# A change to a kernel

A Trainium2 kernel in Tile. Each change is traced through the code before it is run; then its result is given, and at the end why.

## The inputs

From the reference program:

~~~python
D_MODEL = 2048
BATCH = 1
SEQ = 512
DEPTH = 1
N_MIXERS = 2
GRID_W = 64
N_HEADS = 16
HEAD_DIM = D_MODEL // N_HEADS
WIN_H_MAX = 8
WIN_W = 16
CONV_WIDTH = 31
D_FF = 4 * D_MODEL
N_CONV_LAYERS = (DEPTH + N_MIXERS - 1) // N_MIXERS
N_NA_LAYERS = DEPTH // N_MIXERS
NORM_EPS = 1e-5
kernel_name = "hybrid_conformer_natten_encoder"
_drawn_inputs = setup_inputs
def setup_inputs(seed: int = 0) -> dict:
    key = jax.random.key(seed)
    ks = jax.random.split(key, 24)
    def nrm(k, shape, scale):
        return jax.random.normal(k, shape, jnp.float32) * scale
    d = D_MODEL
    return {
        "x": nrm(ks[0], (BATCH, SEQ, d), 1.0),
        "norm_mix_g": 1.0 + nrm(ks[1], (DEPTH, d), 0.02),
        "norm_ffn_g": 1.0 + nrm(ks[2], (DEPTH, d), 0.02),
        "final_norm_g": 1.0 + nrm(ks[3], (d,), 0.02),
        "conv_w_pw1": nrm(ks[4], (N_CONV_LAYERS, d, 2 * d), d ** -0.5),
        "conv_b_pw1": nrm(ks[5], (N_CONV_LAYERS, 2 * d), 0.02),
        "conv_w_dw": nrm(ks[6], (N_CONV_LAYERS, CONV_WIDTH, d), CONV_WIDTH ** -0.5),
        "conv_b_dw": nrm(ks[7], (N_CONV_LAYERS, d), 0.02),
        "conv_ln_g": 1.0 + nrm(ks[8], (N_CONV_LAYERS, d), 0.02),
        "conv_ln_b": nrm(ks[9], (N_CONV_LAYERS, d), 0.02),
        "conv_w_pw2": nrm(ks[10], (N_CONV_LAYERS, d, d), d ** -0.5),
        "conv_b_pw2": nrm(ks[11], (N_CONV_LAYERS, d), 0.02),
        "na_w_qkv": nrm(ks[12], (N_NA_LAYERS, d, 3 * d), d ** -0.5),
        "na_b_qkv": nrm(ks[13], (N_NA_LAYERS, 3 * d), 0.02),
        "na_rpb": nrm(ks[14], (N_NA_LAYERS, N_HEADS, 2 * WIN_H_MAX - 1, 2 * WIN_W - 1), 0.1),
        "na_w_o": nrm(ks[15], (N_NA_LAYERS, d, d), d ** -0.5),
        "na_b_o": nrm(ks[16], (N_NA_LAYERS, d), 0.02),
        "ffn_w_up": nrm(ks[17], (DEPTH, d, D_FF), d ** -0.5),
        "ffn_w_down": nrm(ks[18], (DEPTH, D_FF, d), D_FF ** -0.5),
    }
def setup_inputs(seed=0):
    import zlib
    import numpy as np
    out = dict(_drawn_inputs(seed))
    spreads = {}
    factors = {'norm_mix_g': 4.394,
     'norm_ffn_g': 3.32,
     'final_norm_g': 8.683,
     'conv_b_pw1': 4.394,
     'conv_ln_g': 4.199,
     'conv_ln_b': 4.88,
     'conv_b_pw2': 3.203,
     'conv_b_dw': 7.13}
    for name, (base, spread) in spreads.items():
        noise = np.random.default_rng([zlib.crc32(name.encode()), seed]).standard_normal(out[name].shape)
        drawn = base * np.exp(spread * noise) if base else spread * noise
        out[name] = __import__('jax').numpy.asarray(drawn.astype(out[name].dtype))
    for name, factor in factors.items():
        out[name] = (out[name] * factor).astype(out[name].dtype)
    return out
~~~

## The kernel

This version passes the check below.

~~~python
from contextlib import ExitStack
import concourse.bass as bass
import concourse.tile as tile
from concourse import mybir
from concourse.masks import make_identity
from concourse._compat import with_exitstack
F32 = mybir.dt.float32
F32R = mybir.dt.float32r
AF = mybir.ActivationFunctionType
ALU = mybir.AluOpType
PSUM = bass.MemoryType.PSUM
P = 128
T = 512
D = 2048
DFF = 8192
NK = D // P
CW = 31
HALF = CW // 2
UW = T + CW - 1
EPS = 1e-5
C_GMIX, C_GFFN, C_GFIN, C_BA, C_BG, C_BDW, C_LNG, C_LNB, C_BPW2 = (16 * i for i in range(9))
HT = T // 2
EDGE = HT + 16
POOL_TAPS = [5] * 14 + [10]
LAST_POOL, LAST_PE = (4, 4), (4, 14)
PE_TAPS = max(LAST_PE)
PRE = 2
PRO_PIECES = 2
SHIFT_FROM = 4
WARM = 16
FF_CHUNK = 1024
FIN_POOL = (3, 7)
@with_exitstack
def conformer_layer(ctx: ExitStack, tc: tile.TileContext, xT, vecs, wdw, w1, w2, wup, wdn, outT):
    nc = tc.nc
    const = ctx.enter_context(tc.tile_pool(name="const", bufs=1))
    acts = ctx.enter_context(tc.tile_pool(name="acts", bufs=1))
    wpool = ctx.enter_context(tc.tile_pool(name="wpool", bufs=4))
    pp = ctx.enter_context(tc.tile_pool(name="pp", bufs=4, space=PSUM))
    vec = const.tile([P, 144], F32, name="vec")
    wd = const.tile([P, NK, CW], F32, name="wd")
    ones = const.tile([P, P], F32, name="ones")
    nc.vector.memset(ones, 1.0)
    ident = const.tile([P, P], F32, name="ident")
    make_identity(nc, ident)
    tiny = const.tile([P, 1], F32, name="tiny")
    nc.scalar.activation(out=tiny, in_=ones[:, 0:1], func=AF.Sigmoid)
    nmean = const.tile([P, P], F32, name="nmean")
    nc.vector.memset(nmean, -1.0 / P)
    mhalf = const.tile([P, 4], F32, name="mhalf")
    nc.vector.memset(mhalf, -0.5)
    def col(base, k):
        return vec[:, base + k : base + k + 1]
    pieces = []
    w1v = w1.rearrange("(k p) (s c) -> p s k c", p=P, s=2)
    for j in range(NK):
        for k in range(0, NK, 4):
            pieces.append((w1v[:, :, k : k + 4, j * P : (j + 1) * P], [P, 2, 4, P]))
    n_p1 = len(pieces)
    def wide(w, r0, c0):
        pieces.append((w[r0 : r0 + 2 * P, c0 : c0 + 512].rearrange("(k p) c -> p k c", p=P), [P, 2, 512]))
    for g in range(4):
        for k in range(0, NK, 2):
            wide(w2, k * P, g * 512)
    for c in range(DFF // FF_CHUNK):
        for g in range(FF_CHUNK // 512):
            for k in range(0, NK, 2):
                wide(wup, k * P, c * FF_CHUNK + g * 512)
        for g in range(4):
            for k in range(0, FF_CHUNK // P, 2):
                wide(wdn, c * FF_CHUNK + k * P, g * 512)
    raws, prepped = {}, {}
    state = {"raw": 0, "prep": 0}
    def fetch(upto):
        while state["raw"] < min(upto, len(pieces)):
            i = state["raw"]
            src, shape = pieces[i]
            r = wpool.tile(shape, F32, tag="wr", name=f"wr{i}")
            if len(shape) == 4:
                for s in range(2):
                    nc.sync.dma_start(out=r[:, s], in_=src[:, s])
            else:
                nc.sync.dma_start(out=r, in_=src)
            raws[i] = r
            state["raw"] += 1
    def prep(upto):
        fetch(upto + 2)
        while state["prep"] < min(upto, len(pieces)):
            i = state["prep"]
            shape = pieces[i][1]
            r = raws.pop(i)
            hi = wpool.tile(shape, F32R, tag="wh", name=f"wh{i}")
            lo = wpool.tile(shape, F32R, tag="wl", name=f"wl{i}")
            eng = nc.gpsimd if PRO_PIECES <= i < n_p1 + 2 else nc.vector
            for sl in (slice(0, 1), slice(1, 2)) if i == 0 else (slice(0, 2),):
                nc.scalar.copy(out=hi[:, sl], in_=r[:, sl])
                eng.tensor_tensor(out=lo[:, sl], in0=r[:, sl], in1=hi[:, sl].bitcast(F32), op=ALU.subtract)
            prepped[i] = (hi, lo)
            state["prep"] += 1
    def mm3(out, wh, wl, xh, xl, start, stop, **kw):
        nc.tensor.matmul(out, lhsT=wh, rhs=xh, start=start, stop=False, **kw)
        nc.tensor.matmul(out, lhsT=wh, rhs=xl, start=False, stop=False, **kw)
        nc.tensor.matmul(out, lhsT=wl, rhs=xh, start=False, stop=stop, **kw)
    def bank(tag, name):
        return pp.tile([P, T], F32, tag=tag, name=name)
    def spread(r, name, pool, out=None):
        n = r.shape[1]
        dg = pool.tile([P, n, P], F32, tag=f"diag{n}", name=f"dg_{name}", bufs=1)
        nc.vector.tensor_tensor(
            out=dg,
            in0=ident[:, None, :].to_broadcast([P, n, P]),
            in1=r[:, :, None].to_broadcast([P, n, P]),
            op=ALU.mult,
        )
        if out is None:
            out = bank("x", f"sp_{name}")[:, 0 : n * P]
        nc.tensor.matmul(out, lhsT=ones, rhs=dg.rearrange("p a b -> p (a b)"), start=True, stop=True)
        return out
    def colsum(b, c0, parts, t0, n, first, last):
        for i, part in enumerate(parts):
            for t in range(n):
                nc.tensor.matmul(
                    b[:, c0 + t : c0 + t + 1],
                    lhsT=part[:, t0 + t * P : t0 + (t + 1) * P],
                    rhs=ones[:, 0:1],
                    start=first and i == 0 and t == 0,
                    stop=last and i == len(parts) - 1,
                    skip_group_check=True,
                )
    def rms_scale(parts, name, pool, t0=0, n=4):
        b = bank("x", f"cs_{name}")
        colsum(b, 0, parts, t0, n, True, True)
        ms = pool.tile([P, n], F32, tag=f"ms{n}", name=f"ms_{name}", bufs=2)
        nc.vector.tensor_scalar(out=ms, in0=b[:, 0:n], scalar1=1.0 / D, scalar2=EPS, op0=ALU.mult, op1=ALU.add)
        r = pool.tile([P, n], F32, tag=f"rr{n}", name=f"rr_{name}", bufs=2)
        nc.gpsimd.tensor_tensor(out=r, in0=ms, in1=mhalf[:, 0:n], op=ALU.pow)
        return spread(r, name, pool)
    p1 = ExitStack()
    ph1 = p1.enter_context(tc.tile_pool(name="ph1", bufs=2, reuse_waits="tile"))
    warm = bank("x", "warm")
    for _ in range(WARM):
        nc.tensor.matmul(warm[:, 0:P], lhsT=ones, rhs=ones, start=True, stop=True)
    xg = [ph1.tile([P, 4, T], F32, tag=f"v{g}", name=f"x{g}", bufs=1) for g in range(4)]
    def load_x(k, n):
        nc.sync.dma_start(
            out=xg[k // 4][:, k % 4 : k % 4 + n, :],
            in_=xT[k * P : (k + n) * P].rearrange("(k p) t -> p k t", p=P),
        )
    nc.scalar.dma_start(out=vec, in_=vecs)
    load_x(0, 1)
    fetch(1)
    load_x(1, 1)
    load_x(2, 2)
    load_x(4, 2)
    fetch(2)
    load_x(6, 2)
    load_x(8, 4)
    fetch(3)
    load_x(12, 4)
    fetch(4)
    nc.sync.dma_start(out=wd, in_=wdw)
    ubuf = [ph1.tile([P, UW], F32, tag=f"u{i}", name=f"u{i}", bufs=1) for i in range(3)]
    for u in ubuf:
        nc.gpsimd.memset(u[:, 0:HALF], 0.0)
        nc.gpsimd.memset(u[:, HALF + T : UW], 0.0)
    def x_of(k):
        return xg[k // 4][:, k % 4, :]
    def split_scaled(pool, tag, name, src, g):
        hi = pool.tile([P, T], F32R, tag=tag[0], name=f"{name}h", bufs=1)
        lo = pool.tile([P, T], F32R, tag=tag[1], name=f"{name}l", bufs=1)
        nc.scalar.activation(out=hi, in_=src, func=AF.Copy, scale=g)
        nc.vector.scalar_tensor_tensor(
            out=lo, in0=src, scalar=g, in1=hi.bitcast(F32), op0=ALU.mult, op1=ALU.subtract
        )
        return hi, lo
    ah, al = [None] * NK, [None] * NK
    ssp = bank("x", "ssx")
    ss = ph1.tile([P, T], F32, tag="S", name="ss", bufs=1)
    for k in range(NK):
        if k % 4 == 0:
            prep(k // 4 + 1)
        ah[k], al[k] = split_scaled(acts, (f"a{2 * k}", f"a{2 * k + 1}"), f"hx{k}", x_of(k), col(C_GMIX, k))
    for k in range(NK):
        sq = ph1.tile([P, T], F32, tag="sq", name=f"sqx{k}")
        if k % 2:
            nc.gpsimd.tensor_mul(out=sq, in0=x_of(k), in1=x_of(k))
        else:
            nc.scalar.activation(out=sq, in_=x_of(k), func=AF.Square)
        if k == 0:
            nc.vector.tensor_copy(out=ssp, in_=sq)
        else:
            nc.vector.tensor_add(out=ss if k == NK - 1 else ssp, in0=sq, in1=ssp)
    def pw1(j, t0=0, n=T, more=False):
        pa, pg = bank("mm", f"pa{j}_{t0}")[:, 0:n], bank("mm", f"pg{j}_{t0}")[:, 0:n]
        for k in range(0, NK, 4):
            i = 4 * j + k // 4
            prep(min(i + 4, n_p1))
            wh, wl = prepped[i] if more else prepped.pop(i)
            for kk in range(4):
                xh, xl = ah[k + kk][:, t0 : t0 + n], al[k + kk][:, t0 : t0 + n]
                for s, b in ((0, pa), (1, pg)):
                    mm3(b, wh[:, s, kk], wl[:, s, kk], xh, xl, k + kk == 0, k + kk == NK - 1)
        return pa, pg
    vg = [None] * 4
    box = {}
    def glu(j, pa, pg, t0=0):
        n = pa.shape[1]
        tg = ph1.tile([P, T], F32, tag="tg", name=f"tg{j}_{t0}", bufs=1)[:, 0:n]
        if j < PRE:
            nc.vector.tensor_mul(out=tg, in0=pg, in1=box["rmix"])
            pg = tg
        nc.scalar.activation(out=tg, in_=pg, func=AF.Sigmoid, bias=col(C_BG, j))
        if j == NK - 1 and t0:
            nc.scalar.activation(out=tiny, in_=tg[:, 0:1], func=AF.Silu)
        if j < PRE:
            ta = ph1.tile([P, T], F32, tag="ta", name=f"ta{j}", bufs=1)
            nc.vector.tensor_mul(out=ta, in0=pa, in1=box["rmix"])
            pa = ta
        nc.vector.scalar_tensor_tensor(
            out=ubuf[j % 3][:, HALF + t0 : HALF + t0 + n],
            in0=pa,
            scalar=col(C_BA, j),
            in1=tg,
            op0=ALU.add,
            op1=ALU.mult,
        )
    def conv(j, npool, npe=0, t0=0, n=T):
        u = ubuf[j % 3][:, t0 : t0 + n + CW - 1]
        pc = box["nkt"][:, t0 : t0 + n] if j >= SHIFT_FROM else None
        for c in range(npool):
            pm = ph1.tile([P, T], F32, tag="pm", name=f"pm{j}_{t0}_{c}", bufs=3)[:, 0:n]
            if c == 0:
                nc.scalar.activation(
                    out=pm, in_=u[:, 0:n], func=AF.Identity, scale=wd[:, j, 0:1], bias=col(C_BDW, j)
                )
            else:
                nc.scalar.activation(out=pm, in_=u[:, c : c + n], func=AF.Copy, scale=wd[:, j, c : c + 1])
            if pc is None:
                pc = pm
            else:
                pn = ph1.tile([P, T], F32, tag="pc", name=f"pc{j}_{t0}_{c}")[:, 0:n]
                nc.gpsimd.tensor_add(out=pn, in0=pc, in1=pm)
                pc = pn
        if npe:
            acce = bank("mm", f"acce{t0}")[:, 0:n]
            for i in range(npe):
                c = CW - 1 - i
                nc.tensor.matmul(acce, lhsT=box["dgw"][:, i], rhs=u[:, c : c + n], start=i == 0, stop=i == npe - 1)
        vt = ph1.tile([P, T], F32, tag="vt", name=f"vt{j}_{t0}")[:, 0:n]
        chain = [bank("x", f"acc{j}_{t0}{i}")[:, 0:n] for i in range(2)]
        end = CW - npe
        for c in range(npool, end):
            acc = chain[(c - npool) % 2]
            if c < npool + 2:
                nc.vector.tensor_scalar_mul(out=acc, in0=u[:, c : c + n], scalar1=wd[:, j, c : c + 1])
            else:
                nc.vector.scalar_tensor_tensor(
                    out=acc if c < end - 1 else vt,
                    in0=u[:, c : c + n],
                    scalar=wd[:, j, c : c + 1],
                    in1=acc,
                    op0=ALU.mult,
                    op1=ALU.add,
                )
        nc.vector.tensor_add(out=vt, in0=vt, in1=chain[(end - npool) % 2])
        if j % 4 == 0:
            vg[j // 4] = ph1.tile([P, 4, T], F32, tag=f"v{j // 4}", name=f"v{j // 4}", bufs=1)
        v = vg[j // 4][:, j % 4, t0 : t0 + n]
        if j == NK - 1:
            if npe:
                nc.vector.tensor_add(out=vt, in0=vt, in1=acce)
            nc.vector.tensor_add(out=v, in0=vt, in1=pc)
        else:
            nc.gpsimd.tensor_add(out=v, in0=vt, in1=pc)
    def shift():
        kb = bank("x", "kb")
        nc.tensor.matmul(kb, lhsT=nmean, rhs=vg[0][:, 0, :], start=True, stop=True)
        box["nkt"] = ph1.tile([P, T], F32, name="nkt", bufs=1)
        nc.scalar.copy(out=box["nkt"], in_=kb)
    def sums(j):
        v = vg[j // 4][:, j % 4, :]
        if j < SHIFT_FROM:
            nc.gpsimd.tensor_add(out=v, in0=v, in1=box["nkt"])
        sq = ph1.tile([P, T], F32, tag="sq", name=f"sq{j}")
        nc.scalar.activation(out=sq, in_=v, func=AF.Square)
        if j == 0:
            box["S"] = ph1.tile([P, T], F32, tag="S", name="S", bufs=1)
            box["Q"] = ph1.tile([P, T], F32, tag="Q", name="Q", bufs=1)
            nc.gpsimd.tensor_copy(out=box["S"], in_=v)
            nc.gpsimd.tensor_copy(out=box["Q"], in_=sq)
        else:
            nc.gpsimd.tensor_add(out=box["S"], in0=box["S"], in1=v)
            nc.gpsimd.tensor_add(out=box["Q"], in0=box["Q"], in1=sq)
    for j in range(NK - 1):
        banks = pw1(j)
        if j == 0:
            rbank = rms_scale([ss], "mix", ph1)
            box["rmix"] = ph1.tile([P, T], F32, name="rmix", bufs=1)
            nc.scalar.copy(out=box["rmix"], in_=rbank)
        if j == PRE - 1:
            for k in range(NK):
                t = ph1.tile([P, T], F32, tag="pm", name=f"xn{k}", bufs=3)
                nc.vector.tensor_mul(out=t, in0=x_of(k), in1=rbank)
                ah[k], al[k] = split_scaled(acts, (f"a{2 * k}", f"a{2 * k + 1}"), f"hn{k}", t, col(C_GMIX, k))
        glu(j, *banks)
        if j == 3:
            shift()
            for i in range(2):
                sums(i)
        if j >= 1:
            conv(j - 1, POOL_TAPS[j - 1])
            if j >= 3:
                sums(j - 1)
        if j == NK - 3:
            box["dgw"] = ph1.tile([P, PE_TAPS, P], F32, name="dgw", bufs=1)
            for i in range(PE_TAPS):
                c = CW - 1 - i
                nc.scalar.activation(out=box["dgw"][:, i], in_=ident, func=AF.Copy, scale=wd[:, NK - 1, c : c + 1])
    last = NK - 1
    halves = (0, HT)
    banks_a = pw1(last, 0, EDGE, more=True)
    conv(last - 1, POOL_TAPS[last - 1])
    sums(last - 1)
    banks_b = pw1(last, HT, HT)
    glu(last, *banks_a)
    conv(last, LAST_POOL[0], LAST_PE[0], 0, HT)
    glu(last, *(b[:, EDGE - HT : HT] for b in banks_b), EDGE)
    S, Q = box["S"], box["Q"]
    def ln_stats(h):
        t0 = halves[h]
        vlast = vg[last // 4][:, last % 4, :]
        sq = ph1.tile([P, T], F32, tag="sq", name=f"sql{h}")
        nc.scalar.activation(out=sq[:, t0 : t0 + HT], in_=vlast[:, t0 : t0 + HT], func=AF.Square)
        cb = bank("x", f"lnsum{h}")
        colsum(cb, 0, [S], t0, 2, True, False)
        colsum(cb, 2, [Q], t0, 2, False, False)
        colsum(cb, 0, [vlast], t0, 2, False, True)
        colsum(cb, 2, [sq], t0, 2, False, True)
        nmu = ph1.tile([P, 2], F32, name=f"nmu{h}", bufs=1)
        nc.vector.tensor_scalar_mul(out=nmu, in0=cb[:, 0:2], scalar1=-1.0 / D)
        m2 = ph1.tile([P, 2], F32, name=f"m2{h}", bufs=1)
        nc.vector.tensor_mul(out=m2, in0=nmu, in1=nmu)
        var = ph1.tile([P, 2], F32, name=f"var{h}", bufs=1)
        nc.vector.scalar_tensor_tensor(
            out=var, in0=cb[:, 2:4], scalar=1.0 / D, in1=m2, op0=ALU.mult, op1=ALU.subtract
        )
        nc.vector.tensor_scalar(out=var, in0=var, scalar1=0.0, scalar2=EPS, op0=ALU.max, op1=ALU.add)
        lnr = ph1.tile([P, 2], F32, name=f"lnr{h}", bufs=1)
        nc.gpsimd.tensor_tensor(out=lnr, in0=var, in1=mhalf[:, 0:2], op=ALU.pow)
        sb = bank("x", f"lnsp{h}")
        spread(nmu, f"mu{h}", ph1, sb[:, 0:HT])
        nc.scalar.copy(out=mus[:, t0 : t0 + HT], in_=sb[:, 0:HT])
        spread(lnr, f"lnr{h}", ph1, sb[:, HT:T])
        return sb[:, HT:T]
    sh, sl = [None] * NK, [None] * NK
    mus = ph1.tile([P, T], F32, tag="rmix2", name="mus", bufs=1)
    def ln(k, h, on_vector):
        tok = slice(halves[h], halves[h] + HT)
        v = vg[k // 4][:, k % 4, tok]
        t = ph1.tile([P, T], F32, tag="pc", name=f"lt{k}_{h}")[:, 0:HT]
        (nc.vector if on_vector else nc.gpsimd).tensor_add(out=t, in0=v, in1=mus[:, tok])
        t2 = ph1.tile([P, T], F32, tag="vt", name=f"lu{k}_{h}")[:, 0:HT]
        nc.vector.tensor_mul(out=t2, in0=t, in1=rstd[h])
        s = ph1.tile([P, T], F32, tag="pm", name=f"ls{k}_{h}", bufs=3)[:, 0:HT]
        nc.scalar.activation(out=s, in_=t2, func=AF.Silu, scale=col(C_LNG, k), bias=col(C_LNB, k))
        if h == 0:
            sh[k] = acts.tile([P, T], F32R, tag=f"a{2 * k}", name=f"sh{k}")
            sl[k] = acts.tile([P, T], F32R, tag=f"a{2 * k + 1}", name=f"sl{k}")
        nc.scalar.copy(out=sh[k][:, tok], in_=s)
        nc.vector.tensor_sub(out=sl[k][:, tok], in0=s, in1=sh[k][:, tok].bitcast(F32))
    rstd = [ln_stats(0)]
    conv(last, LAST_POOL[1], LAST_PE[1], HT, HT)
    prep(n_p1 + 4)
    for k in range(3):
        ln(k, 0, k < 2)
    rstd.append(ln_stats(1))
    for k in range(3, 8):
        ln(k, 0, False)
    for k in range(8):
        ln(k, 1, k < 2)
    for k in range(8, NK):
        for h in range(2):
            ln(k, h, False)
    p1.close()
    ph2 = ctx.enter_context(tc.tile_pool(name="ph2", bufs=2, reuse_waits="tile"))
    ng = {"n": 0}
    pi = {"i": n_p1}
    def group(nk, rows_hi, rows_lo, midway=None, split=0):
        tag = "mm" if ng["n"] % 2 == 0 else "x"
        n = ng["n"]
        ng["n"] += 1
        banks = [bank(tag, f"g{n}_{m}") for m in range(4)]
        i0 = pi["i"]
        pi["i"] += nk // 2
        spans = [(h * HT, HT, p) for h in range(2) for p in range(split)]
        spans += [(0, T, p) for p in range(split, nk // 2)]
        for t0, w, p in spans:
            prep(i0 + p + 3)
            if midway is not None and p == nk // 4:
                midway()
            wh, wl = prepped[i0 + p]
            tok = slice(t0, t0 + w)
            order = [(kk, m) for kk in range(2) for m in range(4)]
            if w < T:
                order = [(kk, m) for m in range(4) for kk in range(2)]
            for kk, m in order:
                k = 2 * p + kk
                c = slice(m * P, (m + 1) * P)
                mm3(
                    banks[m][:, tok],
                    wh[:, kk, c],
                    wl[:, kk, c],
                    rows_hi[k][:, tok],
                    rows_lo[k][:, tok],
                    k == 0 and t0 == 0,
                    k == nk - 1,
                    skip_group_check=split > 0,
                )
        return banks
    hT = [ph2.tile([P, 4, T], F32, tag=f"h{g}", name=f"h{g}", bufs=1) for g in range(4)]
    for g in range(4):
        nc.sync.dma_start(out=hT[g], in_=xT[g * 4 * P : (g + 1) * 4 * P].rearrange("(k p) t -> p k t", p=P))
    gh, gl = [], []
    Q2 = ph2.tile([P, T], F32, tag="Q2", name="Q2", bufs=1)
    for g in range(4):
        banks = group(NK, sh, sl, split=4 if g == 0 else 0)
        for m in range(4):
            k = 4 * g + m
            h = hT[g][:, m, :]
            nc.vector.scalar_tensor_tensor(
                out=h, in0=banks[m], scalar=col(C_BPW2, k), in1=h, op0=ALU.add, op1=ALU.add
            )
            if g < 3:
                hi, lo = split_scaled(ph2, (f"b{2 * k}", f"b{2 * k + 1}"), f"g{k}", h, col(C_GFFN, k))
            else:
                hi, lo = split_scaled(acts, (f"a{16 + 2 * m}", f"a{17 + 2 * m}"), f"g{k}", h, col(C_GFFN, k))
            gh.append(hi)
            gl.append(lo)
            sq = ph2.tile([P, T], F32, tag="sq", name=f"sqh{k}")
            nc.scalar.activation(out=sq, in_=h, func=AF.Square)
            if k == 0:
                nc.gpsimd.tensor_copy(out=Q2, in_=sq)
            else:
                nc.gpsimd.tensor_add(out=Q2, in0=Q2, in1=sq)
    r2 = const.tile([P, T], F32, name="r2")
    def ffn_scale():
        nc.scalar.copy(out=r2, in_=rms_scale([Q2], "ffn", ph2))
    n_chunks = DFF // FF_CHUNK
    kc = FF_CHUNK // P
    Q3 = ph2.tile([P, T], F32, tag="Q2", name="Q3", bufs=1)
    for c in range(n_chunks):
        zh, zl = [], []
        for g in range(kc // 4):
            banks = group(NK, gh, gl, ffn_scale if c == 0 and g == 0 else None)
            for m in range(4):
                k = 4 * g + m
                t = acts.tile([P, T], F32, tag=f"a{24 + k % 3}", name=f"zt{c}_{k}")
                nc.vector.scalar_tensor_tensor(
                    out=t, in0=banks[m], scalar=0.0, in1=r2, op0=ALU.max, op1=ALU.mult
                )
                z = acts.tile([P, T], F32, tag=f"a{27 + k % 3}", name=f"z{c}_{k}")
                nc.scalar.activation(out=z, in_=t, func=AF.Square)
                hi = acts.tile([P, T], F32R, tag=f"a{2 * k}", name=f"zh{c}_{k}")
                lo = acts.tile([P, T], F32R, tag=f"a{2 * k + 1}", name=f"zl{c}_{k}")
                nc.scalar.copy(out=hi, in_=z)
                nc.vector.tensor_sub(out=lo, in0=z, in1=hi.bitcast(F32))
                zh.append(hi)
                zl.append(lo)
        for g in range(4):
            end = c == n_chunks - 1
            tail = end and g == 3
            banks = group(kc, zh, zl, split=kc // 2 if tail else 0)
            for t0, w in ((0, HT), (HT, HT)) if tail else ((0, T),):
                tok = slice(t0, t0 + w)
                parts = [Q3]
                for m in range(4):
                    k = 4 * g + m
                    h = hT[g][:, m, tok]
                    nc.vector.tensor_add(out=h, in0=h, in1=banks[m][:, tok])
                    if end:
                        sq = ph2.tile([P, T], F32, tag=f"b{k}", name=f"sqo{k}_{t0}", bufs=1)
                        nc.scalar.activation(out=sq[:, tok], in_=h, func=AF.Square)
                        nc.scalar.activation(out=h, in_=h, func=AF.Copy, scale=col(C_GFIN, k))
                        if t0:
                            parts.append(sq)
                        elif k == 0:
                            nc.vector.tensor_copy(out=Q3[:, tok], in_=sq[:, tok])
                        else:
                            nc.vector.tensor_add(out=Q3[:, tok], in0=Q3[:, tok], in1=sq[:, tok])
                if not tail:
                    continue
                rf = rms_scale(parts, f"fin{t0}", ph2, t0, 2)
                rfs = ph2.tile([P, T], F32, tag="sq", name=f"rfs{t0}")[:, 0:HT]
                nc.scalar.copy(out=rfs, in_=rf)
                for gg in range(4):
                    for k2 in range(0, 4, 2):
                        h2 = hT[gg][:, k2 : k2 + 2, tok]
                        if 2 * gg + k2 // 2 in FIN_POOL:
                            nc.gpsimd.tensor_mul(out=h2, in0=h2, in1=rfs[:, None, :].to_broadcast([P, 2, HT]))
                        else:
                            nc.vector.tensor_mul(out=h2, in0=h2, in1=rf[:, None, :].to_broadcast([P, 2, HT]))
                    nc.sync.dma_start(
                        out=outT[4 * gg * P : 4 * (gg + 1) * P, tok].rearrange("(k p) t -> p k t", p=P),
                        in_=hT[gg][:, :, tok],
                    )
def kernel(**inputs):
    import numpy as np
    import concourse.bacc as bacc
    from concourse.bass_utils import run_bass_kernel_spmd
    a = {k: np.asarray(v) for k, v in inputs.items()}
    def cols(v):
        return v.reshape(-1, P).T
    arrays = {
        "xT": np.ascontiguousarray(a["x"][0].T),
        "vecs": np.ascontiguousarray(
            np.concatenate(
                [
                    cols(a["norm_mix_g"][0]),
                    cols(a["norm_ffn_g"][0]),
                    cols(a["final_norm_g"]),
                    cols(a["conv_b_pw1"][0]),
                    cols(a["conv_b_dw"][0]),
                    cols(a["conv_ln_g"][0]),
                    cols(a["conv_ln_b"][0]),
                    cols(a["conv_b_pw2"][0]),
                ],
                axis=1,
            )
        ),
        "wdw": np.ascontiguousarray(a["conv_w_dw"][0].reshape(CW, NK, P).transpose(2, 1, 0)),
        "w1": np.ascontiguousarray(a["conv_w_pw1"][0]),
        "w2": np.ascontiguousarray(a["conv_w_pw2"][0]),
        "wup": np.ascontiguousarray(a["ffn_w_up"][0]),
        "wdn": np.ascontiguousarray(a["ffn_w_down"][0]),
    }
    nc = bacc.Bacc("TRN2", target_bir_lowering=False, num_devices=1)
    args = [
        nc.dram_tensor(n, v.shape, mybir.dt.from_np(v.dtype), kind="ExternalInput").ap() for n, v in arrays.items()
    ]
    out = nc.dram_tensor("outT", (D, T), F32, kind="ExternalOutput").ap()
    with tile.TileContext(nc, schedule_with_timeline_sim=True) as tc:
        conformer_layer(tc, *args, out)
    r = run_bass_kernel_spmd(nc, [arrays], core_ids=[0])
    return np.ascontiguousarray(r.results[0]["outT"].T)[None]
~~~

## The check

Each version is built for the chip and then run in the instruction-level simulator with its race detector on. The run must end, and the outputs must be finite and agree with the reference within bounds. A version can fail by a data race, a semaphore race, a deadlock, NaN or inf, wrong values, a read of memory that it has not written, or a refusal by the build. The simulator fills memory that was never written with NaN and refuses most reads of bytes that still belong to an earlier tile. Tile gives a tile its slot at its first write; tiles of one tag take their slots in the order in which the code first writes them, while other ready work may be reordered; a deadlock over slots is found when the kernel is built. The race detector takes semaphore waits and drains, with what follows from them, as order. Queue order serves between TensorE's matmuls and transposes, except in the row-tile case below; on another engine it does not order a compute instruction's write after an earlier compute instruction's read, whatever the distance. It also counts as data races, when nothing orders them, two engines on one PSUM bank and 32-partition quadrant, reads included; two matmuls from different row tiles of one tiling mode into one bank and quadrant; and two Pool instructions in which different Q7 cores both read or both write the same 16 partitions, the cores being counted from each operand's start partition. A wait on an engine's compute instruction covers its earlier compute instructions. Most reads of SBUF or PSUM bytes last written under another tensor's name are refused, padding included.

## Change 1, to the kernel above

~~~diff
--- before.py
+++ after.py
@@ -25,9 +25,14 @@
 LAST_POOL, LAST_PE = (4, 4), (4, 14)
 PE_TAPS = max(LAST_PE)
 PRE = 2
-PRO_PIECES = 2
+SQ_ENG = "APAAAPAAAPAAAPAA"
+PRO_PIECES = 4
 SHIFT_FROM = 4
-WARM = 16
+WARM = 12
+X_AT = (1, 3, 6)
+PE_AT = (4, 9, 11)
+LN_FIRST = 3
+LN_AT = ((0, 2), (0, 3), (HT, 0))
 FF_CHUNK = 1024
 FIN_POOL = (3, 7)
 @with_exitstack
@@ -36,7 +41,8 @@
     const = ctx.enter_context(tc.tile_pool(name="const", bufs=1))
     acts = ctx.enter_context(tc.tile_pool(name="acts", bufs=1))
     wpool = ctx.enter_context(tc.tile_pool(name="wpool", bufs=4))
-    pp = ctx.enter_context(tc.tile_pool(name="pp", bufs=4, space=PSUM))
+    pp = ctx.enter_context(tc.tile_pool(name="pp", bufs=1, space=PSUM))
+    ctx.enter_context(tc.manual_schedule(engines={mybir.EngineType.PE}))
     vec = const.tile([P, 144], F32, name="vec")
     wd = const.tile([P, NK, CW], F32, name="wd")
     ones = const.tile([P, P], F32, name="ones")
@@ -101,8 +107,9 @@
         nc.tensor.matmul(out, lhsT=wh, rhs=xh, start=start, stop=False, **kw)
         nc.tensor.matmul(out, lhsT=wh, rhs=xl, start=False, stop=False, **kw)
         nc.tensor.matmul(out, lhsT=wl, rhs=xh, start=False, stop=stop, **kw)
+    banks_of = {"mm": 4, "x": 3, "y": 1}
     def bank(tag, name):
-        return pp.tile([P, T], F32, tag=tag, name=name)
+        return pp.tile([P, T], F32, tag=tag, name=name, bufs=banks_of[tag])
     def spread(r, name, pool, out=None):
         n = r.shape[1]
         dg = pool.tile([P, n, P], F32, tag=f"diag{n}", name=f"dg_{name}", bufs=1)
@@ -127,17 +134,17 @@
                     stop=last and i == len(parts) - 1,
                     skip_group_check=True,
                 )
-    def rms_scale(parts, name, pool, t0=0, n=4):
+    def rms_sum(parts, name, pool, t0=0, n=4):
         b = bank("x", f"cs_{name}")
         colsum(b, 0, parts, t0, n, True, True)
         ms = pool.tile([P, n], F32, tag=f"ms{n}", name=f"ms_{name}", bufs=2)
         nc.vector.tensor_scalar(out=ms, in0=b[:, 0:n], scalar1=1.0 / D, scalar2=EPS, op0=ALU.mult, op1=ALU.add)
         r = pool.tile([P, n], F32, tag=f"rr{n}", name=f"rr_{name}", bufs=2)
         nc.gpsimd.tensor_tensor(out=r, in0=ms, in1=mhalf[:, 0:n], op=ALU.pow)
-        return spread(r, name, pool)
+        return r
     p1 = ExitStack()
     ph1 = p1.enter_context(tc.tile_pool(name="ph1", bufs=2, reuse_waits="tile"))
-    warm = bank("x", "warm")
+    warm = bank("y", "warm")
     for _ in range(WARM):
         nc.tensor.matmul(warm[:, 0:P], lhsT=ones, rhs=ones, start=True, stop=True)
     xg = [ph1.tile([P, 4, T], F32, tag=f"v{g}", name=f"x{g}", bufs=1) for g in range(4)]
@@ -180,23 +187,25 @@
         if k % 4 == 0:
             prep(k // 4 + 1)
         ah[k], al[k] = split_scaled(acts, (f"a{2 * k}", f"a{2 * k + 1}"), f"hx{k}", x_of(k), col(C_GMIX, k))
-    for k in range(NK):
-        sq = ph1.tile([P, T], F32, tag="sq", name=f"sqx{k}")
-        if k % 2:
-            nc.gpsimd.tensor_mul(out=sq, in0=x_of(k), in1=x_of(k))
+        sq = ph1.tile([P, T], F32, tag=("sq", "vt", "pc")[k % 3], name=f"sqx{k}")
+        eng = SQ_ENG[k]
+        if eng == "A":
+            nc.scalar.activation(out=sq, in_=x_of(k), func=AF.Square)
         else:
-            nc.scalar.activation(out=sq, in_=x_of(k), func=AF.Square)
+            (nc.gpsimd if eng == "P" else nc.vector).tensor_mul(out=sq, in0=x_of(k), in1=x_of(k))
         if k == 0:
             nc.vector.tensor_copy(out=ssp, in_=sq)
         else:
             nc.vector.tensor_add(out=ss if k == NK - 1 else ssp, in0=sq, in1=ssp)
-    def pw1(j, t0=0, n=T, more=False):
+    def pw1(j, t0=0, n=T, more=False, hooks=None):
         pa, pg = bank("mm", f"pa{j}_{t0}")[:, 0:n], bank("mm", f"pg{j}_{t0}")[:, 0:n]
         for k in range(0, NK, 4):
             i = 4 * j + k // 4
             prep(min(i + 4, n_p1))
             wh, wl = prepped[i] if more else prepped.pop(i)
             for kk in range(4):
+                if hooks and k + kk in hooks:
+                    hooks[k + kk]()
                 xh, xl = ah[k + kk][:, t0 : t0 + n], al[k + kk][:, t0 : t0 + n]
                 for s, b in ((0, pa), (1, pg)):
                     mm3(b, wh[:, s, kk], wl[:, s, kk], xh, xl, k + kk == 0, k + kk == NK - 1)
@@ -224,9 +233,9 @@
             op0=ALU.add,
             op1=ALU.mult,
         )
-    def conv(j, npool, npe=0, t0=0, n=T):
+    def conv(j, npool, t0=0, n=T, acce=None, npe=0):
         u = ubuf[j % 3][:, t0 : t0 + n + CW - 1]
-        pc = box["nkt"][:, t0 : t0 + n] if j >= SHIFT_FROM else None
+        pc = None
         for c in range(npool):
             pm = ph1.tile([P, T], F32, tag="pm", name=f"pm{j}_{t0}_{c}", bufs=3)[:, 0:n]
             if c == 0:
@@ -241,46 +250,58 @@
                 pn = ph1.tile([P, T], F32, tag="pc", name=f"pc{j}_{t0}_{c}")[:, 0:n]
                 nc.gpsimd.tensor_add(out=pn, in0=pc, in1=pm)
                 pc = pn
-        if npe:
-            acce = bank("mm", f"acce{t0}")[:, 0:n]
-            for i in range(npe):
-                c = CW - 1 - i
-                nc.tensor.matmul(acce, lhsT=box["dgw"][:, i], rhs=u[:, c : c + n], start=i == 0, stop=i == npe - 1)
         vt = ph1.tile([P, T], F32, tag="vt", name=f"vt{j}_{t0}")[:, 0:n]
-        chain = [bank("x", f"acc{j}_{t0}{i}")[:, 0:n] for i in range(2)]
+        if n < T:
+            b = bank("x", f"acc{j}_{t0}")
+            chain = [b[:, 0:n], b[:, n : 2 * n]]
+        else:
+            chain = [bank("x", f"acc{j}_{i}") for i in range(2)]
         end = CW - npe
         for c in range(npool, end):
             acc = chain[(c - npool) % 2]
-            if c < npool + 2:
+            src = acc
+            if c == npool and j >= SHIFT_FROM:
+                src = box["kb"][:, t0 : t0 + n]
+            elif c < npool + 2:
                 nc.vector.tensor_scalar_mul(out=acc, in0=u[:, c : c + n], scalar1=wd[:, j, c : c + 1])
-            else:
-                nc.vector.scalar_tensor_tensor(
-                    out=acc if c < end - 1 else vt,
-                    in0=u[:, c : c + n],
-                    scalar=wd[:, j, c : c + 1],
-                    in1=acc,
-                    op0=ALU.mult,
-                    op1=ALU.add,
-                )
+                continue
+            nc.vector.scalar_tensor_tensor(
+                out=acc if c < end - 1 else vt,
+                in0=u[:, c : c + n],
+                scalar=wd[:, j, c : c + 1],
+                in1=src,
+                op0=ALU.mult,
+                op1=ALU.add,
+            )
         nc.vector.tensor_add(out=vt, in0=vt, in1=chain[(end - npool) % 2])
         if j % 4 == 0:
             vg[j // 4] = ph1.tile([P, 4, T], F32, tag=f"v{j // 4}", name=f"v{j // 4}", bufs=1)
         v = vg[j // 4][:, j % 4, t0 : t0 + n]
         if j == NK - 1:
             if npe:
-                nc.vector.tensor_add(out=vt, in0=vt, in1=acce)
+                nc.vector.tensor_add(out=vt, in0=vt, in1=acce[:, t0 : t0 + n])
             nc.vector.tensor_add(out=v, in0=vt, in1=pc)
         else:
             nc.gpsimd.tensor_add(out=v, in0=vt, in1=pc)
+    def conv_pe(acce, t0, n, i0, i1, npe):
+        u = ubuf[(NK - 1) % 3]
+        for i in range(i0, i1):
+            c = CW - 1 - i
+            nc.tensor.matmul(
+                acce[:, t0 : t0 + n],
+                lhsT=box["dgw"][:, i],
+                rhs=u[:, t0 + c : t0 + c + n],
+                start=i == 0,
+                stop=i == npe - 1,
+                skip_group_check=True,
+            )
     def shift():
-        kb = bank("x", "kb")
-        nc.tensor.matmul(kb, lhsT=nmean, rhs=vg[0][:, 0, :], start=True, stop=True)
-        box["nkt"] = ph1.tile([P, T], F32, name="nkt", bufs=1)
-        nc.scalar.copy(out=box["nkt"], in_=kb)
+        box["kb"] = bank("y", "kb")
+        nc.tensor.matmul(box["kb"], lhsT=nmean, rhs=vg[0][:, 0, :], start=True, stop=True)
     def sums(j):
         v = vg[j // 4][:, j % 4, :]
         if j < SHIFT_FROM:
-            nc.gpsimd.tensor_add(out=v, in0=v, in1=box["nkt"])
+            nc.vector.tensor_add(out=v, in0=v, in1=box["kb"])
         sq = ph1.tile([P, T], F32, tag="sq", name=f"sq{j}")
         nc.scalar.activation(out=sq, in_=v, func=AF.Square)
         if j == 0:
@@ -291,17 +312,26 @@
         else:
             nc.gpsimd.tensor_add(out=box["S"], in0=box["S"], in1=v)
             nc.gpsimd.tensor_add(out=box["Q"], in0=box["Q"], in1=sq)
+    def x_sum():
+        with tc.high_priority():
+            box["rr"] = rms_sum([ss], "mix", ph1)
+    def x_scale():
+        with tc.high_priority():
+            box["rbank"] = spread(box["rr"], "mix", ph1)
+            box["rmix"] = ph1.tile([P, T], F32, name="rmix", bufs=1)
+            nc.scalar.copy(out=box["rmix"], in_=box["rbank"])
     for j in range(NK - 1):
-        banks = pw1(j)
-        if j == 0:
-            rbank = rms_scale([ss], "mix", ph1)
-            box["rmix"] = ph1.tile([P, T], F32, name="rmix", bufs=1)
-            nc.scalar.copy(out=box["rmix"], in_=rbank)
+        banks = pw1(j, hooks={X_AT[1]: x_sum, X_AT[2]: x_scale} if j == X_AT[0] else None)
+        if j < PRE - 1:
+            held = banks
+            continue
         if j == PRE - 1:
             for k in range(NK):
                 t = ph1.tile([P, T], F32, tag="pm", name=f"xn{k}", bufs=3)
-                nc.vector.tensor_mul(out=t, in0=x_of(k), in1=rbank)
+                nc.vector.tensor_mul(out=t, in0=x_of(k), in1=box["rbank"])
                 ah[k], al[k] = split_scaled(acts, (f"a{2 * k}", f"a{2 * k + 1}"), f"hn{k}", t, col(C_GMIX, k))
+            if PRE == 2:
+                glu(0, *held)
         glu(j, *banks)
         if j == 3:
             shift()
@@ -322,45 +352,48 @@
     conv(last - 1, POOL_TAPS[last - 1])
     sums(last - 1)
     banks_b = pw1(last, HT, HT)
+    S, Q = box["S"], box["Q"]
+    acce = bank("x", "acce")
     glu(last, *banks_a)
-    conv(last, LAST_POOL[0], LAST_PE[0], 0, HT)
+    conv(last, LAST_POOL[0], 0, HT, acce, LAST_PE[0])
+    conv_pe(acce, 0, HT, 0, LAST_PE[0], LAST_PE[0])
     glu(last, *(b[:, EDGE - HT : HT] for b in banks_b), EDGE)
-    S, Q = box["S"], box["Q"]
+    def ln_sums(h):
+        colsum(cols, 4 * h, [S], halves[h], 2, h == 0, False)
+        colsum(cols, 4 * h + 2, [Q], halves[h], 2, False, False)
     def ln_stats(h):
         t0 = halves[h]
         vlast = vg[last // 4][:, last % 4, :]
         sq = ph1.tile([P, T], F32, tag="sq", name=f"sql{h}")
         nc.scalar.activation(out=sq[:, t0 : t0 + HT], in_=vlast[:, t0 : t0 + HT], func=AF.Square)
-        cb = bank("x", f"lnsum{h}")
-        colsum(cb, 0, [S], t0, 2, True, False)
-        colsum(cb, 2, [Q], t0, 2, False, False)
-        colsum(cb, 0, [vlast], t0, 2, False, True)
-        colsum(cb, 2, [sq], t0, 2, False, True)
+        colsum(cols, 4 * h, [vlast], t0, 2, False, True)
+        colsum(cols, 4 * h + 2, [sq], t0, 2, False, True)
+        c = cols[:, 4 * h : 4 * h + 4]
+        m2 = ph1.tile([P, 2], F32, name=f"m2{h}", bufs=1)
         nmu = ph1.tile([P, 2], F32, name=f"nmu{h}", bufs=1)
-        nc.vector.tensor_scalar_mul(out=nmu, in0=cb[:, 0:2], scalar1=-1.0 / D)
-        m2 = ph1.tile([P, 2], F32, name=f"m2{h}", bufs=1)
+        nc.vector.tensor_scalar_mul(out=nmu, in0=c[:, 0:2], scalar1=-1.0 / D)
         nc.vector.tensor_mul(out=m2, in0=nmu, in1=nmu)
         var = ph1.tile([P, 2], F32, name=f"var{h}", bufs=1)
         nc.vector.scalar_tensor_tensor(
-            out=var, in0=cb[:, 2:4], scalar=1.0 / D, in1=m2, op0=ALU.mult, op1=ALU.subtract
+            out=var, in0=c[:, 2:4], scalar=1.0 / D, in1=m2, op0=ALU.mult, op1=ALU.subtract
         )
         nc.vector.tensor_scalar(out=var, in0=var, scalar1=0.0, scalar2=EPS, op0=ALU.max, op1=ALU.add)
         lnr = ph1.tile([P, 2], F32, name=f"lnr{h}", bufs=1)
         nc.gpsimd.tensor_tensor(out=lnr, in0=var, in1=mhalf[:, 0:2], op=ALU.pow)
-        sb = bank("x", f"lnsp{h}")
-        spread(nmu, f"mu{h}", ph1, sb[:, 0:HT])
-        nc.scalar.copy(out=mus[:, t0 : t0 + HT], in_=sb[:, 0:HT])
-        spread(lnr, f"lnr{h}", ph1, sb[:, HT:T])
-        return sb[:, HT:T]
+        return nmu, lnr
+    def ln_mean(h, nmu):
+        b = rstd[:, HT:T] if h == 0 else cols[:, HT:T]
+        spread(nmu, f"mu{h}", ph1, b)
+        nc.scalar.copy(out=mus[:, halves[h] : halves[h] + HT], in_=b)
     sh, sl = [None] * NK, [None] * NK
-    mus = ph1.tile([P, T], F32, tag="rmix2", name="mus", bufs=1)
+    mus = ph1.tile([P, T], F32, name="mus", bufs=1)
     def ln(k, h, on_vector):
         tok = slice(halves[h], halves[h] + HT)
         v = vg[k // 4][:, k % 4, tok]
         t = ph1.tile([P, T], F32, tag="pc", name=f"lt{k}_{h}")[:, 0:HT]
         (nc.vector if on_vector else nc.gpsimd).tensor_add(out=t, in0=v, in1=mus[:, tok])
         t2 = ph1.tile([P, T], F32, tag="vt", name=f"lu{k}_{h}")[:, 0:HT]
-        nc.vector.tensor_mul(out=t2, in0=t, in1=rstd[h])
+        nc.vector.tensor_mul(out=t2, in0=t, in1=rstd[:, tok])
         s = ph1.tile([P, T], F32, tag="pm", name=f"ls{k}_{h}", bufs=3)[:, 0:HT]
         nc.scalar.activation(out=s, in_=t2, func=AF.Silu, scale=col(C_LNG, k), bias=col(C_LNB, k))
         if h == 0:
@@ -368,36 +401,53 @@
             sl[k] = acts.tile([P, T], F32R, tag=f"a{2 * k + 1}", name=f"sl{k}")
         nc.scalar.copy(out=sh[k][:, tok], in_=s)
         nc.vector.tensor_sub(out=sl[k][:, tok], in0=s, in1=sh[k][:, tok].bitcast(F32))
-    rstd = [ln_stats(0)]
-    conv(last, LAST_POOL[1], LAST_PE[1], HT, HT)
+    npe = LAST_PE[1]
+    conv(last, LAST_POOL[1], HT, HT, acce, npe)
+    rstd = bank("x", "rstd")
+    cols = bank("y", "cols")
+    conv_pe(acce, HT, HT, 0, PE_AT[0], npe)
+    ln_sums(0)
+    ln_sums(1)
+    conv_pe(acce, HT, HT, PE_AT[0], PE_AT[1], npe)
+    with tc.high_priority():
+        nmu, lnr = ln_stats(0)
+    conv_pe(acce, HT, HT, PE_AT[1], PE_AT[2], npe)
+    with tc.high_priority():
+        ln_mean(0, nmu)
+    conv_pe(acce, HT, HT, PE_AT[2], npe, npe)
+    with tc.high_priority():
+        spread(lnr, "lnr0", ph1, rstd[:, 0:HT])
+        for k in range(LN_FIRST):
+            ln(k, 0, k < 2)
     prep(n_p1 + 4)
-    for k in range(3):
-        ln(k, 0, k < 2)
-    rstd.append(ln_stats(1))
-    for k in range(3, 8):
+    for k in range(LN_FIRST, 8):
         ln(k, 0, False)
-    for k in range(8):
-        ln(k, 1, k < 2)
-    for k in range(8, NK):
-        for h in range(2):
-            ln(k, h, False)
-    p1.close()
-    ph2 = ctx.enter_context(tc.tile_pool(name="ph2", bufs=2, reuse_waits="tile"))
+    def second_sums():
+        box["b"] = ln_stats(1)
+    def second_mean():
+        ln_mean(1, box["b"][0])
+    def second_scale():
+        spread(box["b"][1], "lnr1", ph1, rstd[:, HT:T])
+        for k in range(8):
+            ln(k, 1, k < 2)
+        for k in range(8, NK):
+            for h in range(2):
+                ln(k, h, False)
+        p1.close()
     ng = {"n": 0}
     pi = {"i": n_p1}
-    def group(nk, rows_hi, rows_lo, midway=None, split=0):
-        tag = "mm" if ng["n"] % 2 == 0 else "x"
+    def group(nk, rows_hi, rows_lo, hooks=None, split=0):
         n = ng["n"]
         ng["n"] += 1
-        banks = [bank(tag, f"g{n}_{m}") for m in range(4)]
+        banks = box["banks"] = [bank("mm" if n % 2 == 0 else "xxxy"[m], f"g{n}_{m}") for m in range(4)]
         i0 = pi["i"]
         pi["i"] += nk // 2
         spans = [(h * HT, HT, p) for h in range(2) for p in range(split)]
         spans += [(0, T, p) for p in range(split, nk // 2)]
         for t0, w, p in spans:
             prep(i0 + p + 3)
-            if midway is not None and p == nk // 4:
-                midway()
+            if hooks and (t0, p) in hooks:
+                hooks[t0, p]()
             wh, wl = prepped[i0 + p]
             tok = slice(t0, t0 + w)
             order = [(kk, m) for kk in range(2) for m in range(4)]
@@ -417,13 +467,21 @@
                     skip_group_check=split > 0,
                 )
         return banks
-    hT = [ph2.tile([P, 4, T], F32, tag=f"h{g}", name=f"h{g}", bufs=1) for g in range(4)]
+    hT = []
+    gh, gl = [], []
+    Q2 = None
     for g in range(4):
-        nc.sync.dma_start(out=hT[g], in_=xT[g * 4 * P : (g + 1) * 4 * P].rearrange("(k p) t -> p k t", p=P))
-    gh, gl = [], []
-    Q2 = ph2.tile([P, T], F32, tag="Q2", name="Q2", bufs=1)
-    for g in range(4):
-        banks = group(NK, sh, sl, split=4 if g == 0 else 0)
+        hooks = {}
+        if g == 0:
+            hooks = {LN_AT[0]: second_sums, LN_AT[1]: second_mean, LN_AT[2]: second_scale}
+        banks = group(NK, sh, sl, hooks, split=4 if g == 0 else 0)
+        if g == 0:
+            ph2 = ctx.enter_context(tc.tile_pool(name="ph2", bufs=2, reuse_waits="tile"))
+            for i in range(4):
+                t = ph2.tile([P, 4, T], F32, tag=f"h{i}", name=f"h{i}", bufs=1)
+                nc.sync.dma_start(out=t, in_=xT[i * 4 * P : (i + 1) * 4 * P].rearrange("(k p) t -> p k t", p=P))
+                hT.append(t)
+            Q2 = ph2.tile([P, T], F32, tag="Q2", name="Q2", bufs=1)
         for m in range(4):
             k = 4 * g + m
             h = hT[g][:, m, :]
@@ -443,15 +501,18 @@
             else:
                 nc.gpsimd.tensor_add(out=Q2, in0=Q2, in1=sq)
     r2 = const.tile([P, T], F32, name="r2")
+    def ffn_sum():
+        box["rr"] = rms_sum([Q2], "ffn", ph2)
     def ffn_scale():
-        nc.scalar.copy(out=r2, in_=rms_scale([Q2], "ffn", ph2))
+        nc.scalar.copy(out=r2, in_=spread(box["rr"], "ffn", ph2))
+    ffn_hooks = {(0, 3): ffn_sum, (0, 5): ffn_scale}
     n_chunks = DFF // FF_CHUNK
     kc = FF_CHUNK // P
     Q3 = ph2.tile([P, T], F32, tag="Q2", name="Q3", bufs=1)
     for c in range(n_chunks):
         zh, zl = [], []
         for g in range(kc // 4):
-            banks = group(NK, gh, gl, ffn_scale if c == 0 and g == 0 else None)
+            banks = group(NK, gh, gl, ffn_hooks if c == 0 and g == 0 else None)
             for m in range(4):
                 k = 4 * g + m
                 t = acts.tile([P, T], F32, tag=f"a{24 + k % 3}", name=f"zt{c}_{k}")
@@ -468,41 +529,59 @@
                 zl.append(lo)
         for g in range(4):
             end = c == n_chunks - 1
-            tail = end and g == 3
-            banks = group(kc, zh, zl, split=kc // 2 if tail else 0)
-            for t0, w in ((0, HT), (HT, HT)) if tail else ((0, T),):
-                tok = slice(t0, t0 + w)
-                parts = [Q3]
-                for m in range(4):
-                    k = 4 * g + m
-                    h = hT[g][:, m, tok]
-                    nc.vector.tensor_add(out=h, in0=h, in1=banks[m][:, tok])
-                    if end:
-                        sq = ph2.tile([P, T], F32, tag=f"b{k}", name=f"sqo{k}_{t0}", bufs=1)
-                        nc.scalar.activation(out=sq[:, tok], in_=h, func=AF.Square)
-                        nc.scalar.activation(out=h, in_=h, func=AF.Copy, scale=col(C_GFIN, k))
-                        if t0:
-                            parts.append(sq)
-                        elif k == 0:
-                            nc.vector.tensor_copy(out=Q3[:, tok], in_=sq[:, tok])
-                        else:
-                            nc.vector.tensor_add(out=Q3[:, tok], in0=Q3[:, tok], in1=sq[:, tok])
-                if not tail:
-                    continue
-                rf = rms_scale(parts, f"fin{t0}", ph2, t0, 2)
-                rfs = ph2.tile([P, T], F32, tag="sq", name=f"rfs{t0}")[:, 0:HT]
-                nc.scalar.copy(out=rfs, in_=rf)
-                for gg in range(4):
-                    for k2 in range(0, 4, 2):
-                        h2 = hT[gg][:, k2 : k2 + 2, tok]
-                        if 2 * gg + k2 // 2 in FIN_POOL:
-                            nc.gpsimd.tensor_mul(out=h2, in0=h2, in1=rfs[:, None, :].to_broadcast([P, 2, HT]))
-                        else:
-                            nc.vector.tensor_mul(out=h2, in0=h2, in1=rf[:, None, :].to_broadcast([P, 2, HT]))
-                    nc.sync.dma_start(
-                        out=outT[4 * gg * P : 4 * (gg + 1) * P, tok].rearrange("(k p) t -> p k t", p=P),
-                        in_=hT[gg][:, :, tok],
-                    )
+            if end and g == 3:
+                break
+            banks = group(kc, zh, zl)
+            for m in range(4):
+                k = 4 * g + m
+                h = hT[g][:, m, :]
+                nc.vector.tensor_add(out=h, in0=h, in1=banks[m])
+                if end:
+                    sq = ph2.tile([P, T], F32, tag=f"b{k}", name=f"sqo{k}", bufs=1)
+                    nc.scalar.activation(out=sq, in_=h, func=AF.Square)
+                    nc.scalar.activation(out=h, in_=h, func=AF.Copy, scale=col(C_GFIN, k))
+                    if k == 0:
+                        nc.vector.tensor_copy(out=Q3, in_=sq)
+                    else:
+                        nc.vector.tensor_add(out=Q3, in0=Q3, in1=sq)
+    sqs = [ph2.tile([P, T], F32, tag=f"b{12 + m}", name=f"sqo{12 + m}", bufs=1) for m in range(4)]
+    def finish(t0):
+        tok = slice(t0, t0 + HT)
+        for m in range(4):
+            h = hT[3][:, m, tok]
+            nc.vector.tensor_add(out=h, in0=h, in1=box["banks"][m][:, tok])
+            nc.scalar.activation(out=sqs[m][:, tok], in_=h, func=AF.Square)
+            nc.scalar.activation(out=h, in_=h, func=AF.Copy, scale=col(C_GFIN, 12 + m))
+            if t0 == 0:
+                nc.vector.tensor_add(out=Q3[:, tok], in0=Q3[:, tok], in1=sqs[m][:, tok])
+    def fin_sum(t0=0):
+        box["rr"] = rms_sum([Q3] if t0 == 0 else [Q3] + sqs, f"fin{t0}", ph2, t0, 2)
+    def fin_scale(t0=0):
+        tok = slice(t0, t0 + HT)
+        rf = spread(box["rr"], f"fin{t0}", ph2)
+        rfs = ph2.tile([P, T], F32, tag="sq", name=f"rfs{t0}")[:, 0:HT]
+        nc.scalar.copy(out=rfs, in_=rf)
+        for gg in range(4):
+            for k2 in range(0, 4, 2):
+                h2 = hT[gg][:, k2 : k2 + 2, tok]
+                if 2 * gg + k2 // 2 in FIN_POOL:
+                    nc.gpsimd.tensor_mul(out=h2, in0=h2, in1=rfs[:, None, :].to_broadcast([P, 2, HT]))
+                else:
+                    nc.vector.tensor_mul(out=h2, in0=h2, in1=rf[:, None, :].to_broadcast([P, 2, HT]))
+            nc.sync.dma_start(
+                out=outT[4 * gg * P : 4 * (gg + 1) * P, tok].rearrange("(k p) t -> p k t", p=P),
+                in_=hT[gg][:, :, tok],
+            )
+    group(
+        kc,
+        zh,
+        zl,
+        {(HT, 0): lambda: finish(0), (HT, 2): fin_sum, (HT, 3): fin_scale},
+        split=kc // 2,
+    )
+    finish(HT)
+    fin_sum(HT)
+    fin_scale(HT)
 def kernel(**inputs):
     import numpy as np
     import concourse.bacc as bacc
~~~

### Trace

1. The hunks in order.
- Constants: `PRO_PIECES` 4, `WARM` 12, and the new `SQ_ENG`, `X_AT`, `PE_AT`, `LN_FIRST`, `LN_AT`.
- `pp` gets bufs=1 and `tc.manual_schedule(engines={mybir.EngineType.PE})` is entered.
- `bank` takes bufs from `{"mm": 4, "x": 3, "y": 1}`; warm moves to y.
- `rms_scale` becomes `rms_sum`, and the spread is called apart.
- Squares of x go round the tags sq, vt, pc and three engines.
- `pw1` takes hooks.
- `conv` reads `kb` in place of `nkt`, packs both half chains in one bank, and takes `acce` from outside; `conv_pe` is new.
- `shift` keeps `kb` in PSUM (tag y). `sums` uses it on Vector.
- `x_sum` and `x_scale` run inside `pw1(1)`; `held` delays `glu(0)`.
- The layer-norm tail has `cols` (y), `rstd` (x) and `acce` (x).
- `group` takes hooks, with banks on mm or "xxxy"; ph2 opens after group 0.
- FFN hooks are (0,3) and (0,5).
- The last group has the hooks `finish(0)`, `fin_sum`, `fin_scale`, then `finish(HT)`, `fin_sum(HT)`, `fin_scale(HT)`.

2. PSUM space: 4 + 3 + 1 = 8 tiles of [128, 512] fp32, each 2 KiB. The Trainium skill's PSUM page gives 8 banks of 2 KiB per partition, so this fits exactly, with no spare bank.

3. Start of the kernel. `ssx` takes an x slot. `pw1(0)` takes two mm slots and `pw1(1)` the other two. Is a fifth mm bank needed before `glu(0, *held)`? `pa2` comes after both glu calls, and these need only `rmix`, which `x_scale` makes at k=6 of `pw1(1)`. The PE waits there for `ss`, whose producers are DMA, Scalar, Pool and Vector work on x that needs no later matmul. x holds `ssx`, `cs_mix` and `sp_mix`: three of three. `acc0_0` then takes the slot that `ssx` leaves. This closes.

4. Reads of `hx` by `pw1(1)` against writes of `hn`: the tag `a{2*k}` has one slot, and `hn` waits for the release of `hx` after `pw1(1)`. Those matmuls do not need `hn`. Closed by `ah[k], al[k] = split_scaled(...)` standing after `pw1(1)` in the code.

5. `kb` as `in1` in `conv`. The operands are `u` in SBUF, `kb` in PSUM and the output in PSUM: one PSUM tensor input, which Vector allows. `sums` for j < 4 adds `kb` on Vector, not Pool, so Pool does not touch PSUM. `kb` is written in `shift()` at j=3, before `sums(0)` and before `conv(4)`. Does the arithmetic hold? For j ≥ 4 the shift enters chain 0 once, in place of the start of `pc`. It closes.

6. y slot: warm, `kb`, `cols`. `cols` is first written in `ln_sums(0)`; the last reader of `kb` is tap c=4 of `conv(last, LAST_POOL[1], HT, ...)`, which needs only `u` and `kb`. No later matmul is needed, so this handover closes.

7. `acce`. The allocation is `acce = bank("x", "acce")`. Next in the code comes `conv(last, LAST_POOL[0], 0, HT, acce, LAST_PE[0])`, and inside it `nc.vector.tensor_add(out=vt, in0=vt, in1=acce[:, t0 : t0 + n])`. Only after this call stands `conv_pe(acce, 0, HT, 0, LAST_PE[0], LAST_PE[0])`, which writes the tile. Who writes `acce` before its first read? In trace order nobody: for j = 15 with npe = 4 the branch is taken, and the read is traced before the four matmuls.
The same holds for the second half: the conv call with npe = 14 precedes all four `conv_pe` calls on `HT:T`.
Dependencies follow trace order, so the matmuls are ordered after the read (a write after a read) and the read has no producer. A slot is given at the first write, and here that write waits for the read of a tile with no slot. That is a circular need if the scheduler holds the read for a slot, or a read of unwritten bytes if it does not. Which of these the build does first is not shown. In either case it is a fault.

8. `ln_stats(0)` between the `conv_pe` parts. The Vector add of `acce[:, HT:T]` stands before `nmu` in the code, but Vector is not under the manual schedule, so ready work may pass it. `nmu` and `dg_mu0` use tags of their own. No slot cycle appears here beyond step 7.

9. Group 0: n=0, tag mm, so its four banks need `pa15`, `pg15` and the two of `banks_b` released by the glu calls. That closes. The hooks at (0,2), (0,3) and (HT,0) use `cols` and `rstd`, which already hold slots; split=4 gives p = 0..3 on both halves, so all three keys occur. `ln_mean(1)` writes `cols[:, HT:T]` with start, after the column sums were accumulated; by the Trainium skill's PSUM page, first_mm clears bits over the bank and not data, so the finished sums stay.
`p1.close()` runs in the (HT,0) hook, before ph2 opens and before `Q2`.

10. FFN hook: group n=4 is on mm and the hook's `cs_ffn` and spread are on x. The preceding x banks belong to g3, whose readers depend only on earlier matmuls. It closes.

11. Last group. Count n: 4 groups of the pointwise layer are n = 0..3; every chunk has 2 + 4 = 6 groups, 8 chunks, 48 in all, so n runs to 51. In the last chunk `if end and g == 3: break` leaves out one group, which is the `group(kc, zh, zl, {...}, split=kc // 2)` that follows. So n = 51, odd, and `"xxxy"[m]` gives g51_0, g51_1 and g51_2 the three x slots and g51_3 the y slot.

12. The spans are (0, p=0..3), then (HT, p=0..3). All four banks are first written at (0, 0). At (HT, 0) `finish(0)` reads the first half only. At (HT, 2) `fin_sum` runs `b = bank("x", "cs_fin0")` and its matmuls by `colsum`. Is there an x slot? All three belong to g51_0..2. They are released only after `finish(HT)`, which reads `banks[m][:, HT:T]` and depends on the matmuls of (HT, 2) and (HT, 3).

13. Can these matmuls pass `cs_fin0`? TensorE is under `manual_schedule`, and the column sums stand before them in the PE order. The implementation of that call is not printed; read as its name says, PE keeps code order. Then `cs_fin0` waits for a slot of g51, its release waits for `finish(HT)`, that waits for the matmuls at (HT, 2) and (HT, 3), and these stand behind `cs_fin0` on PE. The cycle is closed. The earlier code had the last group on x too, but four x slots were held and the scheduler was free to issue the second-half matmuls before the column sums; that freedom is now gone.

14. Weighing. Step 13 is a slot cycle on every schedule that keeps PE order, and the build finds such cycles. Step 7 is a read traced before its write; it either adds another cycle over a slot or, if the tracer or simulator treats it so, is a read of unwritten memory. A simulator finding would come only after the build, which step 13 already stops. The forecast is a deadlock at build, with an unwritten read of `acce` as the main alternative.

Verdict before the run: it deadlocks (chance of passing: 3 in 100).

### Result

The version deadlocked.

~~~text
DeadlockException: Deadlock detected!
Tile cs_fin0_13647 (needed by I-13648, InstMatmult from kernel.py::129) is waiting for a slot of tag 'x' of pool 'pp' (bufs=3); all of that tag's slots are held by g51_0_13475, g51_1_13476, g51_2_13477.
If the tiles on a line above must be live at the same time, raise bufs= for their tag or give some of them another tag.
  line 620, in kernel: with tile.TileContext(nc, schedule_with_timeline_sim=True) as tc:
~~~

## Trying a fix

Steps 12 and 13 found this: `cs_fin0` waits at line 129 for tag 'x', bufs=3, held by `g51_0`, `g51_1`, `g51_2`. The first-half sums need slots of another tag; "mm" is idle after g50. Step 7's read of `acce` before `conv_pe` needs mending too.

~~~diff
--- before.py
+++ after.py
@@ -111,5 +111,5 @@
     def bank(tag, name):
         return pp.tile([P, T], F32, tag=tag, name=name, bufs=banks_of[tag])
-    def spread(r, name, pool, out=None):
+    def spread(r, name, pool, out=None, tag="x"):
         n = r.shape[1]
         dg = pool.tile([P, n, P], F32, tag=f"diag{n}", name=f"dg_{name}", bufs=1)
@@ -121,5 +121,5 @@
         )
         if out is None:
-            out = bank("x", f"sp_{name}")[:, 0 : n * P]
+            out = bank(tag, f"sp_{name}")[:, 0 : n * P]
         nc.tensor.matmul(out, lhsT=ones, rhs=dg.rearrange("p a b -> p (a b)"), start=True, stop=True)
         return out
@@ -135,6 +135,6 @@
                     skip_group_check=True,
                 )
-    def rms_sum(parts, name, pool, t0=0, n=4):
-        b = bank("x", f"cs_{name}")
+    def rms_sum(parts, name, pool, t0=0, n=4, tag="x"):
+        b = bank(tag, f"cs_{name}")
         colsum(b, 0, parts, t0, n, True, True)
         ms = pool.tile([P, n], F32, tag=f"ms{n}", name=f"ms_{name}", bufs=2)
@@ -278,10 +278,11 @@
             vg[j // 4] = ph1.tile([P, 4, T], F32, tag=f"v{j // 4}", name=f"v{j // 4}", bufs=1)
         v = vg[j // 4][:, j % 4, t0 : t0 + n]
-        if j == NK - 1:
+        def conv_end():
             if npe:
                 nc.vector.tensor_add(out=vt, in0=vt, in1=acce[:, t0 : t0 + n])
             nc.vector.tensor_add(out=v, in0=vt, in1=pc)
-        else:
-            nc.gpsimd.tensor_add(out=v, in0=vt, in1=pc)
+        if j == NK - 1:
+            return conv_end
+        nc.gpsimd.tensor_add(out=v, in0=vt, in1=pc)
     def conv_pe(acce, t0, n, i0, i1, npe):
         u = ubuf[(NK - 1) % 3]
@@ -356,6 +357,7 @@
     acce = bank("x", "acce")
     glu(last, *banks_a)
-    conv(last, LAST_POOL[0], 0, HT, acce, LAST_PE[0])
+    conv_end = conv(last, LAST_POOL[0], 0, HT, acce, LAST_PE[0])
     conv_pe(acce, 0, HT, 0, LAST_PE[0], LAST_PE[0])
+    conv_end()
     glu(last, *(b[:, EDGE - HT : HT] for b in banks_b), EDGE)
     def ln_sums(h):
@@ -403,5 +405,5 @@
         nc.vector.tensor_sub(out=sl[k][:, tok], in0=s, in1=sh[k][:, tok].bitcast(F32))
     npe = LAST_PE[1]
-    conv(last, LAST_POOL[1], HT, HT, acce, npe)
+    conv_end = conv(last, LAST_POOL[1], HT, HT, acce, npe)
     rstd = bank("x", "rstd")
     cols = bank("y", "cols")
@@ -416,4 +418,5 @@
         ln_mean(0, nmu)
     conv_pe(acce, HT, HT, PE_AT[2], npe, npe)
+    conv_end()
     with tc.high_priority():
         spread(lnr, "lnr0", ph1, rstd[:, 0:HT])
@@ -556,8 +559,8 @@
                 nc.vector.tensor_add(out=Q3[:, tok], in0=Q3[:, tok], in1=sqs[m][:, tok])
     def fin_sum(t0=0):
-        box["rr"] = rms_sum([Q3] if t0 == 0 else [Q3] + sqs, f"fin{t0}", ph2, t0, 2)
+        box["rr"] = rms_sum([Q3] if t0 == 0 else [Q3] + sqs, f"fin{t0}", ph2, t0, 2, "mm")
     def fin_scale(t0=0):
         tok = slice(t0, t0 + HT)
-        rf = spread(box["rr"], f"fin{t0}", ph2)
+        rf = spread(box["rr"], f"fin{t0}", ph2, tag="mm")
         rfs = ph2.tile([P, T], F32, tag="sq", name=f"rfs{t0}")[:, 0:HT]
         nc.scalar.copy(out=rfs, in_=rf)
~~~

The four final sum and spread tiles take the four mm slots, which the readers of g50 release without later matmuls. Both reads of `acce` now follow their matmuls, while the readers of `kb` still precede `cols`. PSUM stays at eight banks. The risk is a later fault that the deadlock hid, above all in the layer-norm tail, where `vt` and `pc` of the second half live longer; both tags have two slots. Chance of passing: 80 in 100.

The patched version passed the check.

The run confirms that the patched version builds, and that it passes the simulator; it was not run on a chip. The patch cures the fault by moving the four final sum and spread tiles to "mm", and keeps the hooks and the manual PE order. The `acce` hunks went in with it, and no run tested them alone. They place the second-half adds after the last `conv_pe` part, ahead of `ln(0, 0, ...)` in the code.

## Why change 1 failed

On an engine kept in code order, a tile that the engine writes first may wait only for a slot whose holders can be released without instructions of that engine that stand behind this first write. The body of `manual_schedule` is not printed; that PE keeps code order is read from its name and fits the message.

For the last group, in the kernel before the change, `rms_scale` came after the whole `group(...)` call. All of the group's matmuls stood ahead of the column sums, so the Vector adds that release its banks needed no later matmul.

A second rule concerns `acce`: dependencies follow trace order, so a read traced ahead of the matmuls that should produce its data has no producer in them. Before the change `conv` traced those matmuls ahead of its own read. No run isolates this fault.

On a chip. The build stops while the instructions are being ordered, so no program exists and nothing reaches a chip.

The trace in hindsight. The forecast was right. Steps 11 to 13 decided it.

Step 13 compares with the earlier code by the scheduler's freedom alone. That code also placed the second-half matmuls before the column sums, since `group` returned before `rms_scale`. The change took away this placement together with the freedom.

Step 8 errs in "`nmu` and `dg_mu0` use tags of their own": `dg_mu0` has tag `diag2`, bufs=1, shared with `dg_lnr0`.

Step 1 errs in "three engines": `SQ_ENG` holds only the letters A and P, so the squares of x run on Scalar and Pool alone. The forecast does not rest on it.

Step 7's possible cycle over `acce` was not what the build reported. The read that it found, traced before any write, is real by the code, but its outcome was never run: the patched version calls `conv_end()` after `conv_pe`.

To carry over. When a hook puts matmuls that need a new PSUM slot in the middle of a group on an engine kept in code order, check that the slot's holders can be released without any matmul standing after the hook.
